# A change to a kernel

A Trainium2 kernel in raw Bass. Each change is traced through the code before it is run; then its result is given, and at the end why.

## The inputs

From the reference program:

~~~python
D_MODEL = 1024
BATCH = 1
SEQ = 2048
DEPTH = 2
DEC_BATCH = 8
DEC_SEQ = 4
PAST_LEN = 4096
PAGE_SIZE = 128
HEAD_DIM = 128
H_A = 4
H_B = 4
H_C = 4
H_D = 4
W_A = H_A * HEAD_DIM
W_B = H_B * HEAD_DIM
W_C = H_C * HEAD_DIM
W_D = H_D * HEAD_DIM
CONV_W = 4
CHUNK = 64
Q_BLOCK = 128
D_BRANCHES = ((128, 1), (512, 4), (2048, 16))
D_WIN_MAX = 2048
RET_DECAY_EXP0 = 5.0
ALIBI_MAX_BIAS = 8.0
FORGET_BIAS_INIT = 3.0
EPS = 1e-6
N_EVEN = (DEPTH + 1) // 2
N_ODD = DEPTH // 2
EVEN_SPLITS = (W_A, W_A, W_A, W_A, H_A, H_A, W_B, W_B, W_B, W_B)
ODD_SPLITS = (W_C, W_C, W_C, W_C, H_C, W_D, W_D, W_D, W_D)
EVEN_IN = 4 * W_A + 2 * H_A + 4 * W_B
ODD_IN = 4 * W_C + H_C + 4 * W_D
kernel_name = 'hybrid_deltanet_retention_fox_dilated_step'
F32 = jnp.float32
~~~

The reference program's inputs, by name, type and shape:

~~~text
x_prompt: float32 [1, 2048, 1024]
x_sample: float32 [8, 4, 1024]
cache_fox_k: float32 [320, 1, 128, 4, 128]
cache_fox_v: float32 [320, 1, 128, 4, 128]
cache_fox_logf: float32 [320, 1, 128, 4]
page_table: int32 [8, 32]
cache_win_k: float32 [1, 8, 2048, 4, 128]
cache_win_v: float32 [1, 8, 2048, 4, 128]
state_delta: float32 [1, 8, 4, 128, 128]
state_delta_conv: float32 [1, 8, 3, 1536]
state_ret: float32 [1, 8, 4, 128, 128]
norm_even: float32 [1, 1024]
w_in_even: float32 [1, 1024, 4104]
conv_w: float32 [1, 4, 1536]
a_log: float32 [1, 4]
dt_bias: float32 [1, 4]
a_norm: float32 [1, 128]
b_norm: float32 [1, 512]
w_out_even: float32 [1, 1024, 1024]
norm_odd: float32 [1, 1024]
w_in_odd: float32 [1, 1024, 4100]
c_q_norm: float32 [1, 128]
c_k_norm: float32 [1, 128]
f_bias: float32 [1, 4]
d_q_norm: float32 [1, 128]
d_k_norm: float32 [1, 128]
w_out_odd: float32 [1, 1024, 1024]
~~~

## The kernel

This version passes the check below. Parts that the changes do not touch are left out, as marked.

~~~python
from contextlib import ExitStack
import numpy as np
import concourse.bass as bass
from concourse import mybir
from concourse.alu_op_type import AluOpType as ALU
F32 = mybir.dt.float32
I32 = mybir.dt.int32
ACT = mybir.ActivationFunctionType
X = mybir.AxisListType.X
P = 128
D_MODEL = 1024
KT = D_MODEL // P
# ... lines 13 to 21 left out
HD = H * P
G = 4
PAGE = 128
NPG = 32
NPHYS = 320
WBUF = 2048
WT = 7
# ... lines 29 to 36 left out
def shape_constants():
# ... lines 38 to 61 left out
    c["page_reset"] = np.broadcast_to((np.arange(H * NPG) % NPG != 0)[None, :], (P, H * NPG))
# ... lines 63 to 89 left out
    for h in range(H):
# ... lines 91 to 95 left out
        ds = s[None, :] - s[:, None]
        ret[h, :TS, 258:290] = np.where(same & (ds >= 0), np.exp(np.maximum(ds, 0) * lg[h]) * SCALE, 0)
# ... lines 98 to 108 left out
def repeat(ap, axis, n):
    ap = ap.unsqueeze(axis)
    shape = list(ap.shape)
    shape[axis] = n
    return ap.broadcast_to(shape)
def clear(nc, sems):
    with nc.Block() as block:
        @block.gpsimd
        def _(pool):
            for s in sems:
                pool.sem_clear(s)
class Chip:
    pass
def load_tokens(nc, k, io):
    with ExitStack() as c:
        sem = lambda n: c.enter_context(nc.semaphore(n))
        const_loaded, vec_loaded = sem("const_loaded"), sem("vec_loaded")
        x_loaded = [sem("x_loaded0"), sem("x_loaded1")]
        rows_loaded, rows_turned, rows_copied = sem("rows_loaded"), sem("rows_turned"), sem("rows_copied")
        x_turned, left_copied, right_copied = sem("x_turned"), sem("left_copied"), sem("right_copied")
# ... lines 129 to 131 left out
        vectors = [(k.g_even, io.norm_even[0].rearrange("(k p) -> p k", p=P)),
# ... lines 133 to 139 left out
                   (k.pages, io.page_table.rearrange("b n -> (b n)").unsqueeze(0))]
# ... lines 141 to 188 left out
    clear(nc, [const_loaded, vec_loaded, *x_loaded, rows_loaded, rows_turned, rows_copied, x_turned, left_copied, right_copied])
def token_norms(nc, k, layer):
    with ExitStack() as c:
        sem = lambda n: c.enter_context(nc.semaphore(f"{n}_{layer}"))
        squared, summed, logged, rooted = sem("squared"), sem("summed"), sem("logged"), sem("rooted")
# ... lines 194 to 215 left out
    clear(nc, [squared, summed, logged, rooted])
def row_gates_even(nc, k, io):
    with ExitStack() as c:
        sem = lambda n: c.enter_context(nc.semaphore(n))
        w_loaded, w_zero, w_scaled = sem("gw_loaded"), sem("gw_zero"), sem("gw_scaled")
        row_ready, row_taken = sem("row_ready"), sem("row_taken")
        a_step, d_step = sem("gate_act"), sem("gate_dve")
        turned, cols_ready, stored = sem("gates_turned"), sem("gate_cols"), sem("g_stored")
# ... lines 224 to 296 left out
    clear(nc, [w_loaded, w_zero, w_scaled, row_ready, row_taken, a_step, d_step, turned, cols_ready, stored])
def head_weights(k, io, branch, h, w_loaded, w_scaled):
# ... lines 299 to 302 left out
    def sync(sp):
        for m in range(4):
            sp.dma_start(k.w[:, :, m * P:(m + 1) * P], wv[:, :, bass.ds(h * P + offs[m], P)]).then_inc(w_loaded, 16)
# ... lines 306 to 310 left out
def first_weights(nc, k, io, branch):
    with nc.semaphore(f"w_loaded_{branch}0") as w_loaded, nc.semaphore(f"w_scaled_{branch}0") as w_scaled:
# ... lines 313 to 320 left out
        clear(nc, [w_loaded, w_scaled])
def project_head(nc, k, io, c, branch, h, dst):
    sem = lambda n: c.enter_context(nc.semaphore(f"{n}_{branch}"))
    w_loaded, w_scaled, proj_ready, proj_taken = sem("w_loaded"), sem("w_scaled"), sem("proj_ready"), sem("proj_taken")
# ... lines 325 to 352 left out
class Order:
    def __init__(self, eng, sem):
        self.eng, self.sem, self.n = eng, sem, 0
    def after(self, ins):
        ins.then_inc(self.sem, 1)
        self.n += 1
        self.eng.wait_ge(self.sem, self.n)
def head_A(nc, k, io, h):
    with ExitStack() as c:
        sbuf = lambda n, s: c.enter_context(nc.sbuf_tensor(n, s, F32))[:]
        sem = lambda n: c.enter_context(nc.semaphore(n))
# ... lines 364 to 391 left out
        s = {n: sem(n) for n in names}
# ... lines 393 to 397 left out
        def _(sp):
            sp.dma_start(g_row, io.scr_g[bass.ds(h, 1), :].broadcast_to([P, NT])).then_inc(s["g_loaded"], 16)
            sp.wait_ge(s["conv_out"], 1)
            for m in range(3):
                col = bass.ds(h * P + m * HD, P)
# ... lines 403 to 406 left out
            sp.dma_start(S0, io.state_delta[0, :, bass.ds(h, 1), :, :].rearrange("b o k v -> k (b o) v")).then_inc(s["s_loaded"], 16)
            sp.wait_ge(s["s_kept"], TILES)
            sp.dma_start(io.out_delta_prompt[0, 0, bass.ds(h, 1)].rearrange("o k v -> (o k) v"), S[:, TILES % 2, :]).then_inc(s["out_stored"], 16)
            sp.wait_ge(s["sn_kept"], 1)
            sp.dma_start(io.out_delta_sample[0, :, bass.ds(h, 1), :, :].rearrange("b o k v -> k (b o) v"), S0).then_inc(s["out_stored"], 16)
# ... lines 412 to 414 left out
            sp.dma_start(io.scr_o[bass.ds(h, 1)].rearrange("o p n -> (o p) n"), O).then_inc(s["out_stored"], 16)
# ... lines 416 to 547 left out
        def _(dve):
            d = Order(dve, s["dve_order"])
            for m in range(3):
                dve.memset(raw[:, m, 0:3], 0.0)
                last = dve.tensor_copy(raw[:, m, 3 + T:].rearrange("p (b r) -> p b r", r=7)[:, :, 0:3],
                                       k.conv_cols[:, bass.ds(h + m * H, 1), 0:24].rearrange("p o (b r) -> p (o b) r", r=3))
            d.after(last)
            cw = k.cw_head
            for m in range(3):
                last = dve.tensor_copy(cw[:, m, :], k.conv_cols[:, bass.ds(h + m * H, 1), 24:28].rearrange("p o r -> p (o r)"))
            d.after(last)
            d.after(dve.tensor_copy(hcol[:, 0:2, :], k.gate_cols[:, :, bass.ds(h, 1), :].rearrange("p u o t -> p u (o t)")))
# ... lines 560 to 722 left out
        def _(act):
            a = Order(act, s["act_order"])
            for b in (h, h + H):
                for dst, src in ((io.out_win_k_sample, io.cache_win_k), (io.out_win_v_sample, io.cache_win_v)):
                    act.dma_start(dst[0, bass.ds(b, 1), 0:WBUF - L].rearrange("b (g r) h d -> (b g) (r h d)", g=28),
                                  src[0, bass.ds(b, 1), L:WBUF].rearrange("b (g r) h d -> (b g) (r h d)", g=28)).then_inc(k.windows_shifted, 16)
# ... lines 729 to 767 left out
    clear(nc, w_sems + list(s.values()))
def head_B(nc, k, io, h):
    with ExitStack() as c:
        sbuf = lambda n, s: c.enter_context(nc.sbuf_tensor(n, s, F32))[:]
        sem = lambda n: c.enter_context(nc.semaphore(n))
# ... lines 773 to 786 left out
        s = {n: sem(n) for n in names}
# ... lines 788 to 790 left out
        def _(sp):
            sp.dma_start(ret, io.c_ret[bass.ds(h, 1)].rearrange("o p n -> (o p) n")).then_inc(s["ret_loaded"], 16)
            sp.dma_start(R0, io.state_ret[0, :, bass.ds(h, 1), :, :].rearrange("b o k v -> k (b o) v")).then_inc(s["r0_loaded"], 16)
# ... lines 794 to 796 left out
            sp.dma_start(io.out_ret_prompt[0, 0, bass.ds(h, 1)].rearrange("o k v -> (o k) v"), R[:, TILES % 2, :]).then_inc(s["stored_b"], 16)
            sp.wait_ge(s["rn_kept"], 1)
            sp.dma_start(io.out_ret_sample[0, :, bass.ds(h, 1), :, :].rearrange("b o k v -> k (b o) v"), R0).then_inc(s["stored_b"], 16)
            sp.wait_ge(s["post_b"], 1)
            sp.dma_start(io.scr_o[bass.ds(h + H, 1)].rearrange("o p n -> (o p) n"), O).then_inc(s["stored_b"], 16)
# ... lines 802 to 856 left out
        def _(dve):
            d = Order(dve, s["order_b"])
            dve.memset(R[:, 0, :], 0.0)
            dve.tensor_copy(bn, k.b_norm[:, bass.ds(h, 1)])
# ... lines 861 to 924 left out
    clear(nc, w_sems + list(s.values()))
def output_projection(nc, k, io, layer):
    with ExitStack() as c:
        sem = lambda n: c.enter_context(nc.semaphore(f"{n}_{layer}"))
        wout = c.enter_context(nc.sbuf_tensor(f"wout{layer}", [P, KT, D_MODEL], F32))[:]
        o = k.big[:, 0:2 * KT * CH].rearrange("p (s k n) -> p s k n", s=2, k=KT)
        wo_loaded, o_loaded = sem("wo_loaded"), [sem("o_loaded0"), sem("o_loaded1")]
        y_made, y_added = sem("y_made"), sem("y_added")
# ... lines 933 to 962 left out
    clear(nc, [wo_loaded, *o_loaded, y_made, y_added])
def row_gates_odd(nc, k, io):
    with ExitStack() as c:
        sem = lambda n: c.enter_context(nc.semaphore(n))
        w_loaded, w_scaled = sem("fw_loaded"), sem("fw_scaled")
        row_ready, row_taken = sem("f_row_ready"), sem("f_row_taken")
        a_step, d_step = sem("f_act"), sem("f_dve")
        turned, cols_ready, stored = sem("f_turned"), sem("f_cols"), sem("f_stored")
# ... lines 971 to 1027 left out
    clear(nc, [w_loaded, w_scaled, row_ready, row_taken, a_step, d_step, turned, cols_ready, stored])
def head_attention(nc, k, io, h, branch):
    with ExitStack() as c:
        sbuf = lambda n, s: c.enter_context(nc.sbuf_tensor(f"{n}{branch}", s, F32))[:]
        sem = lambda n: c.enter_context(nc.semaphore(f"{n}_{branch}"))
# ... lines 1033 to 1052 left out
        s = {n: sem(n) for n in names}
# ... lines 1054 to 1064 left out
        def _(sp):
            src = io.scr_f[bass.ds(h, 1), :].broadcast_to([P, T]) if fox else io.c_window[bass.ds(h, 1)].rearrange("o p n -> (o p) n")
# ... lines 1067 to 1071 left out
            for dst, ap in ((kout, ktok), (vout, vtok)):
                sp.dma_start(dst[:, bass.ds(h, 1), :].rearrange("(t p) o d -> p t (o d)", p=P), ap[:, 0:TILES, :]).then_inc(s["stored"], 16)
            if fox:
                for dst, ap in ((ks, ktok), (vs, vtok)):
                    sp.dma_start(dst[:, bass.ds(h, 1), :].rearrange("t o d -> t (o d)"), ap[0:TS, TILES, :]).then_inc(s["stored"], 16)
            else:
                for dst, ap in ((io.out_win_k_sample, ktok), (io.out_win_v_sample, vtok)):
                    for b in range(B):
                        sp.dma_start(dst[0, b, WBUF - L:WBUF, bass.ds(h, 1), :].rearrange("l o d -> l (o d)"), ap[b * L:(b + 1) * L, TILES, :]).then_inc(s["stored"], 16)
            sp.wait_ge(s["o_done"], TILES)
            sp.dma_start(io.scr_o[bass.ds(h + (0 if fox else H), 1)].rearrange("o p n -> (o p) n")[:, 0:T], O[:, 0:T]).then_inc(s["stored"], 16)
# ... lines 1083 to 1160 left out
        def _(dve):
# ... lines 1162 to 1179 left out
            for which, src in ((0, Q[:, 0, T:NT]), (1, Q[:, 1, T:NT]), (2, Q[:, 3, T:NT])):
                dve.tensor_copy(keep[:, which, bass.ds(h, 1), :].rearrange("p o t -> p (o t)"), src)
            dve.tensor_copy((k.foxv if fox else k.winv)[:, bass.ds(h, 1), :].rearrange("t o d -> t (o d)"), vtok[0:TS, TILES, :])
# ... lines 1183 to 1210 left out
                        dve.wait_ge(s["recip_ready"], i)
                        dve.wait_ge(s["o_made"], i)
                        dve.tensor_scalar(otok[:, (i - 1) % 2, :], k.ps[6 + (i - 1) % 2][:, 0:P], stat[:, (i - 1) % 3, 2:3], None,
                                          ALU.mult).then_inc(s["otok_ready"], 1)
                    if step == 2 and i:
                        dve.wait_ge(s["o_turned"], i)
                        dve.tensor_tensor(O[:, (i - 1) * P:i * P], k.ps[6 + (i - 1) % 2][:, P:2 * P], Q[:, 3, (i - 1) * P:i * P],
                                          ALU.mult).then_inc(s["o_done"], 1)
                if i + 2 < TILES:
                    maximum(i + 2)
        @block.scalar
        def _(act):
            act.wait_ge(w_sems[3], NC)
            act.activation(Q[:, 3, :], Q[:, 3, :], ACT.Silu).then_inc(s["gate_done"], 1)
            for m in range(2):
                act.wait_ge(w_sems[3], (m + 2) * NC)
                act.activation(squares[m], Q[:, m, :], ACT.Square).then_inc(s["sq_done"], 1)
                act.wait_ge(s["ss_done"], m + 1)
                for n in range(NC):
                    act.activation(squares[m][:, n * CH:(n + 1) * CH], k.ps[SUMS + n][:, 0:CH], ACT.Ln, bias=k.eps, scale=1.0 / P).then_inc(s["ln_done"], 1)
                act.wait_ge(s["ln_done"], (m + 1) * NC)
                act.activation(squares[m], squares[m], ACT.Exp, scale=-0.5).then_inc(s["root_done"], 1)
            def soft(i):
                n = (i + 1) * P
                act.wait_ge(s["max_ready"], i + 1)
                act.activation(slots[i % 3][:, 0:n], slots[i % 3][:, 0:n], ACT.Exp, bias=stat[:, i % 3, 0:1],
                               accum_out=stat[:, i % 3, 1:2]).then_inc(s["exp_done"], 1)
            soft(0)
            for i in range(TILES):
                if i + 1 < TILES:
                    soft(i + 1)
                for ch in range(2, n_chunks[i]):
                    at = first[i] + ch
                    n = in_chunk(i, ch) * P
                    act.wait_ge(s["wt_made"], at + 1)
                    act.copy(wt[:, at % 2, 0:n], k.ps[4 + at % 2][:, 0:n]).then_inc(s["wt_kept_s"], 1)
    clear(nc, w_sems + list(s.values()))
def sample_new_scores(nc, k, io):
    with ExitStack() as c:
        sem = lambda n: c.enter_context(nc.semaphore(n))
        prefix, dot, negated, centred = sem("new_prefix"), sem("new_dot"), sem("new_negated"), sem("new_centred")
        col = c.enter_context(nc.sbuf_tensor("newcol", [TS, H], F32))[:]
        block = c.enter_context(nc.Block())
        @block.tensor
        def _(pe):
            pe.matmul(k.ps[0][0:TS, 0:H], k.c("s_prefix")[0:TS, :], k.logf_cols[0:TS, TILES, :], start=True, stop=True).then_inc(prefix, 1)
            for f, keep in enumerate((k.foxs, k.wins)):
                for hh in range(H):
                    last = pe.matmul(k.ps[1 + f][0:TS, hh * TS:(hh + 1) * TS], keep[:, 1, hh, :], keep[:, 0, hh, :], start=True, stop=True)
                last.then_inc(dot, 1)
        @block.vector
        def _(dve):
            dve.memset(k.sc_all[:, :, :], -BIG)
            dve.memset(k.qpad[:, :, :, :], 0.0)
            dve.wait_ge(prefix, 1)
            dve.tensor_scalar(col, k.ps[0][0:TS, 0:H], -1.0, None, ALU.mult).then_inc(negated, 1)
            dve.wait_ge(dot, 2)
            dve.wait_ge(negated, 1)
            dve.tensor_tensor(k.snew[:, 0], k.ps[1][0:TS, 0:P].rearrange("p (h t) -> p h t", h=H), repeat(col, 2, TS), ALU.add).then_inc(centred, 1)
            dve.wait_ge(centred, 1)
            dve.tensor_tensor(k.snew[:, 0], k.snew[:, 0], repeat(k.c("s_bias")[0:TS, :], 1, H), ALU.add)
            dve.tensor_tensor(k.snew[:, 1], k.ps[2][0:TS, 0:P].rearrange("p (h t) -> p h t", h=H),
                              k.c("s_window")[0:TS, :].rearrange("p (h t) -> p h t", h=H), ALU.add)
    clear(nc, [prefix, dot, negated, centred])
def sample_attention(nc, k, io, b):
    with ExitStack() as c:
        sbuf = lambda n, s: c.enter_context(nc.sbuf_tensor(n, s, F32))[:]
        sem = lambda n: c.enter_context(nc.semaphore(n))
        RING = 4
        ITEMS = NPG + WT
        GR = 4 * H
        GROUPS = -(-ITEMS // G)
        FOX_GROUPS = NPG // G
        kring, kt = sbuf("kring", [P, RING, HD]), sbuf("kt", [P, 2, H, G * P])
        srow = sbuf("srow", [GR, 2, G * P])
        vwin = sbuf("vwin", [P, WT, HD])
        vslot = [k.big[:, i * HD:(i + 1) * HD] for i in range(28)] + [k.rstd[:, i * HD:(i + 1) * HD] for i in range(4)]
        pr = sbuf("pr", [P, NPG + 1 + WT + 1, GR])
        lfp = sbuf("lfp", [NPG, PAGE * H])
        lft, pre, later, fbias = [sbuf(n, [P, H * NPG]) for n in ("lft", "pre", "later", "fbias")]
# ... lines 1291 to 1297 stand in the diff
        s = {n: sem(n) for n in names}
        block = c.enter_context(nc.Block())
        sc = k.sc_all
        kf, vf = io.cache_fox_k.rearrange("n o t h d -> n t (o h d)"), io.cache_fox_v.rearrange("n o t h d -> n t (o h d)")
        lf = io.cache_fox_logf.rearrange("n o t h -> n (o t h)")
        kw, vw = (a[0].rearrange("b r h d -> b r (h d)") for a in (io.cache_win_k, io.cache_win_v))
        by_act = lambda p: p % 2 == 1 or p >= 36
        kept_by = lambda p: ("kt_kept_s" if by_act(p) else "kt_kept_v", sum(by_act(x) == by_act(p) for x in range(p + 1)))
        in_group = lambda g: min(G, ITEMS - G * g)
        parts = (slice(0, NPG + 1), slice(NPG + 1, NPG + 2 + WT))
        scores_at = (k.ps[4], k.ps[5][:, 0:WT * GR])
        small = (k.ps[6], k.ps[7])
        def window_tile(src, i):
# ... lines 1311 to 1338 stand in the diff
                pe.wait_ge(k_loaded[p % RING], 16 * (p // RING + 1))
                if p >= 2:
                    name, count = kept_by(p - 2)
                    pe.wait_ge(s[name], count)
                for hh in range(H):
                    last = pe.transpose(k.ps[p % 2][:, hh * P:(hh + 1) * P], kring[:, p % RING, hh * P:(hh + 1) * P], k.c("ident"))
                last.then_inc(s["k_turned"], 1)
            def score(g):
                for p in range(G * g, G * g + in_group(g)):
                    name, count = kept_by(p)
                    pe.wait_ge(s[name], count)
                if g == 0:
                    pe.wait_ge(s["q_ready"], 1)
                if g >= 2:
                    pe.wait_ge(s["rows_kept"], g - 1)
                n = in_group(g) * P
                for hh in range(H):
                    last = pe.matmul(k.ps[2 + g % 2][0:GR, 0:n], k.qpad[:, int(g >= FOX_GROUPS), hh, :], kt[:, g % 2, hh, 0:n],
                                     start=(hh == 0), stop=(hh == H - 1))
                last.then_inc(s["rows_made"], 1)
            def turn_scores(g):
                pe.wait_ge(s["rows_kept"], g + 1)
                f = int(g >= FOX_GROUPS)
                for i in range(in_group(g)):
                    at = GR * (G * g + i - NPG * f)
                    last = pe.transpose(scores_at[f][:, at:at + GR], srow[:, g % 2, i * P:(i + 1) * P], k.c("ident")[0:GR, 0:GR])
                last.then_inc(s["scores_turned"], 1)
            def turn_maxima(f):
                pe.wait_ge(s["max_cols"], f + 1)
                pe.transpose(small[f][0:GR, 0:P], mx[:, f, :], k.c("ident")).then_inc(s["max_turned"], 1)
            def spread_maxima(f):
                pe.wait_ge(s["max_diag"], f + 1)
                pe.matmul(small[f][:, P:P + GR], k.c("ones")[0:GR, :], mdiag[:, f, :], start=True, stop=True).then_inc(s["max_made"], 1)
            def output(f):
                pe.wait_ge(s["sums_ready"], f + 1)
                pe.matmul(k.ps[2 + f][:, 0:GR], k.c("ones"), sm[:, f, :], start=True, stop=True).then_inc(s["sums_made"], 1)
                pe.wait_ge(s["ov_ready"], f + 1)
                for hh in range(H):
                    last = pe.matmul(k.ps[4 + f][:, 0:GR], ov[:, f, hh * P:(hh + 1) * P], k.c("ident")[0:GR, 0:GR],
                                     start=(hh == 0), stop=(hh == H - 1))
                last.then_inc(s["ot_made"], 1)
            for p in range(ITEMS):
                turn_keys(p)
                if p % G == 1 and p > G:
                    score(p // G - 1)
                if p % G == 3 and p > G:
                    turn_scores(p // G - 1)
                if p == NPG + 2:
                    pe.wait_ge(s["lf_loaded"], 16 * NPG)
                    for hh in range(H):
                        last = pe.transpose(k.ps[6][:, hh * NPG:(hh + 1) * NPG], lfp.rearrange("p (t h) -> p h t", h=H)[:, hh, :], k.c("ident")[0:NPG, 0:NPG])
                    last.then_inc(s["lf_turned"], 1)
                if p == NPG + 4:
                    pe.wait_ge(s["later_ready"], 1)
                    pe.matmul(k.ps[7][:, 0:P], k.c("later"), lft, start=True, stop=False)
                    pe.matmul(k.ps[7][:, 0:P], k.c("ones"), later, start=False, stop=True).then_inc(s["fbias_made"], 1)
            score(GROUPS - 1)
            turn_scores(GROUPS - 2)
            turn_maxima(0)
# ... lines 1398 to 1405 stand in the diff
                if p == 12:
                    spread_maxima(1)
            pe.matmul(k.ps[0][0:GR, :], pr[0:TS, NPG, :], k.foxv.rearrange("t h d -> t (h d)"), start=False, stop=True).then_inc(s["pv_made"], 1)
            pe.wait_ge(s["exp_done"], 2)
            pe.wait_ge(s["vw_loaded"], 16 * WT)
            for i in range(WT):
                pe.matmul(k.ps[1][0:GR, :], pr[:, NPG + 1 + i, :], vwin[:, i, :], start=(i == 0), stop=False)
            pe.matmul(k.ps[1][0:GR, :], pr[0:TS, NPG + 1 + WT, :], k.winv.rearrange("t h d -> t (h d)"), start=False, stop=True).then_inc(s["pv_made"], 1)
            output(0)
            output(1)
        def take_keys(eng, copy, p, kept):
            g = p // G
            eng.wait_ge(s["k_turned"], p + 1)
            if g >= 2 and p % G < 2:
                eng.wait_ge(s["rows_made"], g - 1)
            copy(kt[:, g % 2, :, (p % G) * P:(p % G + 1) * P], k.ps[p % 2].rearrange("p (h t) -> p h t", h=H)).then_inc(s[kept], 1)
        @block.vector
        def _(dve):
            d = Order(dve, s["order"])
            for f, keep in enumerate((k.foxs, k.wins)):
                for hh in range(H):
                    last = dve.tensor_copy(k.qpad[:, f, hh, L * hh:L * hh + L], keep[:, 0, hh, bass.ds(b * L, L)])
            last.then_inc(s["q_ready"], 1)
            for f, blk in ((0, NPG), (1, NPG + 1 + WT)):
                dve.tensor_copy(sc[0:TS, blk, :].rearrange("p (h q) -> p h q", h=H), k.snew[:, f, :, bass.ds(b * L, L)])
            for p in range(ITEMS):
                if not by_act(p):
                    take_keys(dve, dve.tensor_copy, p, "kt_kept_v")
            dve.wait_ge(s["lf_turned"], 1)
            d.after(dve.tensor_copy(lft, k.ps[6][:, 0:P]))
            d.after(dve.tensor_tensor_scan(pre, k.c("page_reset"), lft, 0.0, ALU.mult, ALU.add))
            p3 = pre.rearrange("p (h n) -> p h n", h=H)
            dve.tensor_tensor(later.rearrange("p (h n) -> p h n", h=H), repeat(p3[:, :, NPG - 1], 2, NPG), p3, ALU.subtract).then_inc(s["later_ready"], 1)
            dve.wait_ge(s["fbias_made"], 1)
            d.after(dve.tensor_copy(fbias, k.ps[7][:, 0:P]))
            def maxima(f):
                dve.tensor_reduce(mx[:, f, :], sc[:, parts[f], :].rearrange("p n g -> p g n"), X, ALU.max).then_inc(s["max_cols"], 1)
            def shift(f):
                dve.wait_ge(s["max_turned"], f + 1)
                d.after(dve.tensor_reduce(mrow[:, f:f + 1], small[f][0:GR, 0:P], X, ALU.max))
                dve.tensor_scalar(mdiag[:, f, :], k.c("ident")[0:GR, 0:GR], mrow[:, f:f + 1], None, ALU.mult).then_inc(s["max_diag"], 1)
                dve.wait_ge(s["max_made"], f + 1)
                n = parts[f].stop - parts[f].start
                dve.tensor_tensor(pr[:, parts[f], :], sc[:, parts[f], :], repeat(small[f][:, P:P + GR], 1, n), ALU.subtract).then_inc(s["shifted"], 1)
            def sums(f):
                dve.wait_ge(s["exp_done"], f + 1)
                dve.tensor_reduce(sm[:, f, :], pr[:, parts[f], :].rearrange("p n g -> p g n"), X, ALU.add).then_inc(s["sums_ready"], 1)
            dve.wait_ge(s["scores_turned"], FOX_GROUPS)
            d.after(dve.tensor_tensor(sc[:, 0:NPG, :].rearrange("p n (h q) -> p n h q", h=H), scores_at[0].rearrange("p (n h q) -> p n h q", n=NPG, h=H),
                                      repeat(fbias.rearrange("p (h n) -> p n h", h=H), 3, L), ALU.add))
            maxima(0)
            shift(0)
            dve.wait_ge(s["scores_turned"], GROUPS)
            d.after(dve.tensor_tensor(sc[:, NPG + 1:NPG + 1 + WT, :], scores_at[1].rearrange("p (n g) -> p n g", n=WT),
                                      k.c("window_past").rearrange("p (n g) -> p n g", n=WT), ALU.add))
            maxima(1)
            shift(1)
            sums(0)
            sums(1)
            for f in range(2):
                dve.wait_ge(s["pv_made"], f + 1)
                dve.tensor_tensor(ov[:, f, :], k.ps[f][0:GR, :], k.c("head_cols")[0:GR, :], ALU.mult).then_inc(s["ov_ready"], 1)
            for f, keep in enumerate((k.foxs, k.wins)):
                dve.wait_ge(s["sums_made"], f + 1)
                d.after(dve.reciprocal(rs[:, f, :], k.ps[2 + f][:, 0:GR]))
                dve.wait_ge(s["ot_made"], f + 1)
                d.after(dve.tensor_tensor(res[:, f, :], k.ps[4 + f][:, 0:GR], rs[:, f, :], ALU.mult))
                dve.tensor_tensor(k.osample[:, f * H:(f + 1) * H, bass.ds(b * L, L)], res[:, f, :].rearrange("p (h q) -> p h q", h=H),
                                  keep[:, 2, :, bass.ds(b * L, L)], ALU.mult)
        @block.scalar
        def _(act):
            def take_scores(g):
                act.wait_ge(s["rows_made"], g + 1)
                if g >= 2:
# ... lines 1480 to 1495 stand in the diff
            @block.sync
            def _(sp):
                sp.dma_start(io.scr_o[:, :, T:NT].rearrange("k p n -> p k n"), k.osample).then_inc(stored, 16)
                sp.wait_ge(stored, 16)
        clear(nc, [stored])
def write_tokens(nc, k, io):
    with ExitStack() as c:
        sem = lambda n: c.enter_context(nc.semaphore(n))
        turned, left, right, stored = sem("y_turned"), sem("y_left"), sem("y_right"), [sem("y_stored0"), sem("y_stored1")]
        row = c.enter_context(nc.sbuf_tensor("yrow", [P, 2, D_MODEL], F32))
        block = c.enter_context(nc.Block())
        @block.tensor
        def _(pe):
            for t in range(TILES + 1):
                n = P if t < TILES else TS
                for half, taken in ((0, left), (1, right)):
                    if t >= 2:
                        pe.wait_ge(taken, t - 1)
                    for j in range(4):
                        last = pe.transpose(k.ps[half + 2 * (t % 2)][0:n, j * P:(j + 1) * P], k.xT[:, 4 * half + j, t * P:t * P + n], k.c("ident"))
                    last.then_inc(turned, 1)
        @block.vector
        def _(dve):
            for t in range(TILES + 1):
                n = P if t < TILES else TS
                dve.wait_ge(turned, 2 * t + 1)
                if t >= 2:
                    dve.wait_ge(stored[t % 2], 16 * (t // 2))
                dve.tensor_copy(row[0:n, t % 2, 0:512], k.ps[2 * (t % 2)][0:n, :]).then_inc(left, 1)
        @block.scalar
        def _(act):
            for t in range(TILES + 1):
                n = P if t < TILES else TS
                act.wait_ge(turned, 2 * t + 2)
                if t >= 2:
                    act.wait_ge(stored[t % 2], 16 * (t // 2))
                act.copy(row[0:n, t % 2, 512:1024], k.ps[1 + 2 * (t % 2)][0:n, :]).then_inc(right, 1)
        @block.sync
        def _(sp):
            for t in range(TILES + 1):
                n = P if t < TILES else TS
                sp.wait_ge(left, t + 1)
                sp.wait_ge(right, t + 1)
                dst = io.out_y_prompt[0, t * P:t * P + n, :] if t < TILES else io.out_y_sample.rearrange("b l d -> (b l) d")
                sp.dma_start(dst, row[0:n, t % 2, :]).then_inc(stored[t % 2], 16)
            sp.wait_ge(stored[0], 16 * 9)
            sp.wait_ge(stored[1], 16 * 8)
def build(nc, io, const_names, stop=99):
    with ExitStack() as c:
        sb = lambda n, s, dt=F32: c.enter_context(nc.sbuf_tensor(n, s, dt))[:]
        k = Chip()
        width = io.c_pack.shape[1]
        k.xT, k.rstd = sb("xT", [P, KT, NT]), sb("rstd", [P, NT])
        k.pack = sb("pack", [P, width])
        k.c = lambda n: k.pack[:, const_names[n][0]:const_names[n][0] + const_names[n][1]]
        k.big = sb("big", [P, 4 * NT + KT * 4 * P + NT])
        k.qkvz = k.big[:, 0:4 * NT].rearrange("p (m n) -> p m n", m=4)
        k.w = k.big[:, 4 * NT:4 * NT + KT * 4 * P].rearrange("p (k n) -> p k n", k=KT)
        k.qd = k.big[:, 4 * NT + KT * 4 * P:]
        k.conv_cols, k.cw_head = sb("conv_cols", [P, 12, 28]), sb("cw_head", [P, 3, 4])
        k.gate_cols, k.logf_cols = sb("gate_cols", [P, 2, H, TILES + 1]), sb("logf_cols", [P, TILES + 1, H])
        k.g_even, k.g_odd, k.b_norm = sb("g_even", [P, KT]), sb("g_odd", [P, KT]), sb("b_norm", [P, H])
        k.vec, k.small, k.pages = sb("vec", [P, 5]), sb("small", [36, 4]), sb("pages", [1, B * NPG], I32)
        k.eps, k.one, k.zero = sb("eps", [P, 1]), sb("one", [P, 1]), sb("zero", [P, 324])
        k.ps4 = c.enter_context(nc.psum_tensor("ps0123", [P, 4 * 512], F32))[:]
        k.ps = [k.ps4[:, i * 512:(i + 1) * 512] for i in range(4)]
        k.ps += [c.enter_context(nc.psum_tensor(f"ps{i}", [P, 512], F32))[:] for i in range(4, 8)]
        with nc.semaphore("windows_shifted") as windows_shifted:
            k.windows_shifted = windows_shifted
            with nc.Block() as block:
                @block.vector
                def _(dve):
                    dve.memset(k.eps, EPS)
                    dve.memset(k.one, 1.0)
                    dve.memset(k.zero, 0.0)
                    dve.memset(k.small, 0.0)
            with nc.allow_non_contiguous_dma(reason="a few thousand single words, once"):
                load_tokens(nc, k, io)
            token_norms(nc, k, 0)
            row_gates_even(nc, k, io)
# ... lines 1576 to 1598 left out
            if stop > 6:
                k.qpad = sb("qpad", [P, 2, H, 4 * H])
                k.sc_all = sb("sc_all", [P, NPG + 1 + WT + 1, 4 * H])
# ... lines 1602 to 1699 left out
~~~

## The check

Each version is built for the chip and then run in the instruction-level simulator with its race detector on. The run must end, and the outputs must be finite and agree with the reference within bounds. A version can fail by a data race, a semaphore race, a deadlock, NaN or inf, wrong values, a read of memory that it has not written, or a refusal by the build. The simulator fills memory that was never written with NaN and refuses most reads of bytes that still belong to an earlier tile.

## Change 1, to the kernel above

~~~diff
--- before.py
+++ after.py
@@ -1291,7 +1291,9 @@
         mx, sm, mrow, mdiag, rs = sbuf("mx", [P, 2, GR]), sbuf("sm", [P, 2, GR]), sbuf("mrow", [GR, 2]), sbuf("mdiag", [GR, 2, GR]), sbuf("rs", [P, 2, GR])
         ov, res = srow, sbuf("res", [P, 2, GR])
         k_loaded = [sem(f"k_loaded{i}") for i in range(RING)]
-        names = ["v_loaded", "vw_loaded", "lf_loaded", "k_turned", "kt_kept_v", "kt_kept_s", "rows_made", "rows_kept",
+        VG = 8
+        v_loaded = [sem(f"v_loaded{i}") for i in range(NPG // VG)]
+        names = ["vw_loaded", "lf_loaded", "k_turned", "kt_kept_v", "kt_kept_s", "rows_made", "rows_kept",
                  "scores_turned", "q_ready", "lf_turned", "later_ready", "fbias_made", "max_cols", "max_turned",
                  "max_diag", "max_made", "shifted", "exp_done", "sums_ready", "sums_made", "pv_made", "ov_ready", "ot_made",
                  "order"]
@@ -1311,28 +1313,19 @@
             if i < 3:
                 return src[bass.ds(b, 1), 512 * i:512 * (i + 1), :].rearrange("o (g r) c -> (o g) r c", r=16)[:, 0:4, :]
             return src[bass.ds(b, 1), 1536 + P * (i - 3):1536 + P * (i - 2), :].rearrange("o r c -> (o r) c")
+        def page_of(eng, p):
+            return eng.value_load(k.pages[0:1, bass.ds(b * NPG + p, 1)], min_val=0, max_val=NPHYS - 1)
         @block.sync
         def _(sp):
-            def page_of(p):
-                return sp.value_load(k.pages[0:1, bass.ds(b * NPG + p, 1)], min_val=0, max_val=NPHYS - 1)
-            def values(p):
-                if p < NPG:
-                    sp.dma_start(vslot[p], vf[bass.ds(page_of(p), 1)].rearrange("o t c -> (o t) c")).then_inc(s["v_loaded"], 16)
-                else:
-                    sp.dma_start(vwin[:, p - NPG, :], window_tile(vw, p - NPG)).then_inc(s["vw_loaded"], 16)
             for p in range(ITEMS):
                 if p >= RING:
                     sp.wait_ge(s["k_turned"], p - RING + 1)
                 if p < NPG:
-                    page = page_of(p)
+                    page = page_of(sp, p)
                     sp.dma_start(kring[:, p % RING, :], kf[bass.ds(page, 1)].rearrange("o t c -> (o t) c")).then_inc(k_loaded[p % RING], 16)
                     sp.dma_start(lfp[p:p + 1, :], lf[bass.ds(page, 1), :]).then_inc(s["lf_loaded"], 16)
                 else:
                     sp.dma_start(kring[:, p % RING, :], window_tile(kw, p - NPG)).then_inc(k_loaded[p % RING], 16)
-                if p >= RING:
-                    values(p - RING)
-            for p in range(ITEMS - RING, ITEMS):
-                values(p)
         @block.tensor
         def _(pe):
             def turn_keys(p):
@@ -1398,8 +1391,9 @@
             turn_scores(GROUPS - 1)
             spread_maxima(0)
             pe.wait_ge(s["exp_done"], 1)
-            pe.wait_ge(s["v_loaded"], 16 * NPG)
             for p in range(NPG):
+                if p % VG == 0:
+                    pe.wait_ge(v_loaded[p // VG], 16 * VG)
                 pe.matmul(k.ps[0][0:GR, :], pr[:, p, :], vslot[p], start=(p == 0), stop=False)
                 if p == 6:
                     turn_maxima(1)
@@ -1480,16 +1474,25 @@
                     act.wait_ge(s["scores_turned"], g - 1)
                 n = in_group(g) * P
                 act.copy(srow[:, g % 2, 0:n], k.ps[2 + g % 2][0:GR, 0:n]).then_inc(s["rows_kept"], 1)
+            def values(p):
+                if p < NPG:
+                    act.dma_start(vslot[p], vf[bass.ds(page_of(act, p), 1)].rearrange("o t c -> (o t) c")).then_inc(v_loaded[p // VG], 16)
+                else:
+                    act.dma_start(vwin[:, p - NPG, :], window_tile(vw, p - NPG)).then_inc(s["vw_loaded"], 16)
             for p in range(ITEMS):
                 if by_act(p):
                     take_keys(act, act.copy, p, "kt_kept_s")
+                if p >= RING:
+                    values(p - RING)
+            for p in range(ITEMS - RING, ITEMS):
+                values(p)
                 if p % G == 1 and p > G:
                     take_scores(p // G - 1)
             take_scores(GROUPS - 1)
             for f in range(2):
                 act.wait_ge(s["shifted"], f + 1)
                 act.activation(pr[:, parts[f], :], pr[:, parts[f], :], ACT.Exp).then_inc(s["exp_done"], 1)
-    clear(nc, k_loaded + list(s.values()))
+    clear(nc, k_loaded + v_loaded + list(s.values()))
 def store_sample_heads(nc, k, io):
     with nc.semaphore("sample_stored") as stored:
         with nc.Block() as block:
~~~

### Trace

1. The diff, hunk by hunk.
   - Names: `"v_loaded"` leaves `names`. `VG = 8` and a list `v_loaded` of NPG // VG = 4 semaphores arrive.
   - Sync: `page_of(eng, p)` moves out of the block and takes an engine. `values` and its calls leave sync, so SP now issues only `kring` and `lfp` loads.
   - Tensor: one wait for 16 * NPG becomes four waits, `pe.wait_ge(v_loaded[p // VG], 16 * VG)`, one every eighth page.
   - Scalar: `values(p)` is defined on `act`. The loop gets `values(p - RING)`, and a second loop `for p in range(ITEMS - RING, ITEMS)` goes in ahead of the existing `if p % G == 1 and p > G: take_scores(p // G - 1)`.
   - Clear: the `v_loaded` list is added to the cleared semaphores.

2. Constants. NPG = 32 and WT = 7, so ITEMS = 39. G = 4 gives GROUPS = ceil(39 / 4) = 10, FOX_GROUPS = 8, RING = 4. ITEMS - RING = 35.

3. The value semaphores. Pages 0..7 each add 16 to `v_loaded[0]`, so it ends at 128, and the wait asks for 16 * 8 = 128. Pages 24..31 do the same for `v_loaded[3]`. Can the wait pass before all eight have landed? 128 is the whole sum of that semaphore's increments, so every engine of every DMA must have posted. The Trainium skill's page on DMA warns that an intermediate count says nothing about which bytes landed; here only the full total is waited for. `vw_loaded` still reaches 16 * 7 and is waited for at `16 * WT`. Both are sound.

4. The new issuing engine. `act.dma_start` targets SBUF slots of `k.big`, `k.rstd` and `vwin`, from DRAM, with no cast and no transpose. ACT already issues a DMA in `head_A` (`act.dma_start(dst[0, ...`), and the skill's DMA page counts ACT among the HWDGE issuers. `page_of(act, p)` reads `k.pages`, whose load is listed in `load_tokens`, long before this block. The operands look legal.

5. Waits that left with the sync calls. `values(p - RING)` used to follow `sp.wait_ge(s["k_turned"], p - RING + 1)`. Does any value slot depend on that wait? `vslot` and `vwin` are separate from `kring`, each slot is written once per call, and the only printed readers in this block are PE's matmuls, which wait on `v_loaded` or `vw_loaded`. Nothing printed needs the removed order.

6. The scalar loop, read with its new indentation. After the change the lines run:
   - `for p in range(ITEMS):` with body `if by_act(p): take_keys(...)` and `if p >= RING: values(p - RING)`.
   - `for p in range(ITEMS - RING, ITEMS):` with body `values(p)` and then `if p % G == 1 and p > G: take_scores(p // G - 1)`.
   - `take_scores(GROUPS - 1)`.
   
   The `if p % G == 1` line is unchanged and stands 16 columns in, so it now belongs to the second loop, which runs p = 35, 36, 37, 38. Only 37 has 37 % 4 == 1, giving `take_scores(8)`. The closing line gives `take_scores(9)`. Earlier the first loop met p = 5, 9, 13, ..., 37 and called groups 0 to 8. Are groups 0 to 7 now taken anywhere else? The only printed increment of `rows_kept` is `act.copy(srow[:, g % 2, 0:n], ...).then_inc(s["rows_kept"], 1)` in `take_scores`, and DVE never writes `srow` as scores in its printed stream. So eight copies are gone, and ACT makes none before the first loop is over.

7. PE against that, from the start.
   - p = 0..4: `turn_keys` waits on `k_loaded` and, from p = 2, on the copy of p - 2. DVE keeps even p and ACT odd p (`by_act` is `p % 2 == 1 or p >= 36`), and these proceed.
   - p = 5: `turn_keys(5)`, then `score(0)`. It waits for keys 0..3 and `q_ready`, all of which come, and `rows_made` becomes 1.
   - p = 6: `turn_keys(6)` only.
   - p = 7: `turn_keys(7)` needs `kept_by(5)`, which is `kt_kept_s` at 3 (p = 1, 3, 5); ACT supplies it. `k_turned` becomes 8. Then 7 % 4 == 3 and 7 > 4, so `turn_scores(0)` runs `pe.wait_ge(s["rows_kept"], 1)`. `rows_kept` is 0.

8. Can ACT reach a `take_scores` while PE stands there? At p = 7 ACT waits for `k_turned` >= 8, which holds, copies, and issues `values(3)`. At p = 8 it only issues `values(4)`. At p = 9 `take_keys` waits for `k_turned` >= 10. `k_turned` is 8, and only PE's `turn_keys(8)` and `turn_keys(9)` could raise it; both come after the blocked `turn_scores(0)` in PE's stream. ACT therefore never leaves the first loop, and the second loop's `take_scores(8)` is out of reach.

9. The other engines. DVE at p = 8 waits for `k_turned` >= 9. SP at p = 11 needs k_turned >= 8 and passes; at p = 12 it needs 9 and stops. GpSimd has no printed part in this block. No engine left can raise `rows_kept` or `k_turned`. The cycle is PE on `rows_kept`, ACT on `k_turned`.

10. Could something else fail sooner? Up to PE's p = 7 the kept waits on `kt` and PS banks 0 and 1 are those of the passing version, and `score(0)` writes `k.ps[2]`, which no engine then reads. The new value DMAs land in slots no printed instruction touches before the stall. The semaphore list grows by three names net, to 32 in this block, against the 256 on the core, of which some are reserved; the total live count cannot be formed. No earlier data race or refusal shows in the printed lines.

11. Weighing. The move of the value loads is in itself sound, with full-count waits. The fault is that the inserted second loop captures the `take_scores` condition, so the first score group is never copied out. PE halts at p = 7 of the first sample call and ACT at p = 9 on every schedule, since no timing can supply the missing increment. The forecast is a deadlock, certain rather than possible, and ahead of any wrong value that missing groups could give.

Verdict before the run: it deadlocks (chance of passing: 2 in 100).

### Result

The version deadlocked.

~~~text
DeadlockException: Deadlock detected!
simulate(): machine quiescent with 13 timeline(s) still parked — deadlock:
  Core 0: ACT waits for PE, PE waits for ACT.
  The program has branches, so an instruction said to be still to come may never run.
  Core 0: ACT is stuck at I-8619 (EventSemaphore, just before kernel.py:1415): k_turned (Sem161) is 8 and must be >= 10. PE I-7907 (Matmult, kernel.py:1337) adds 1 on each pass of its loop, and PE is stuck in that loop at I-7959; 38 more instructions would add to it.
  Core 0: PE is stuck at I-7959 (Matmult, kernel.py:1357): rows_kept (Sem157) is 0 and must be >= 1. ACT I-9233 (TensorCopy, kernel.py:1476) would add 1, but comes 201 instructions after I-8619, where ACT is stuck; 1 more instruction would add to it.
  Core 0: SP is stuck at I-10305 (FusedRegOps, just before kernel.py:1317): k_turned (Sem161) is 8 and must be >= 9. PE I-7907 (Matmult, kernel.py:1337) adds 1 on each pass of its loop, and PE is stuck in that loop at I-7959; 38 more instructions would add to it.
  Core 0: PL is stuck at I-9259 (EventSemaphore, just before kernel.py:119): barrier_Pool_Activation_PE_DVE_SP_gather (Sem96) is 0 and must be >= 4. ACT I-9
~~~

## Trying a fix

Steps 6 to 9 found this: PE's line is `turn_scores(0)` with `rows_kept` 0, needing 1; ACT's is `take_keys` at p = 9 with `k_turned` 8, needing 10; SP's needs 9. The Pool line is cut. The repair must return `take_scores` to the first loop.

~~~diff
--- before.py
+++ after.py
@@ -1483,10 +1483,10 @@
                 if by_act(p):
                     take_keys(act, act.copy, p, "kt_kept_s")
+                if p % G == 1 and p > G:
+                    take_scores(p // G - 1)
                 if p >= RING:
                     values(p - RING)
             for p in range(ITEMS - RING, ITEMS):
                 values(p)
-                if p % G == 1 and p > G:
-                    take_scores(p // G - 1)
             take_scores(GROUPS - 1)
             for f in range(2):
~~~

The first loop again calls groups 0 to 8 at p = 5, 9, ..., 37, and the closing line takes group 9, so `rows_kept` reaches 10 in the passing order. Value loads add no semaphore wait to ACT; all 39 are issued before it waits for `shifted`. Each `v_loaded` totals 128 and is cleared. The remaining risk is a fault in the unprinted lines or the ACT loads that the stall hid; a pass is likely. Chance of passing: 93 in 100.

The patched version passed the check.

The run confirms that `take_scores` in the first loop lets the block finish with outputs within bounds; the patched version was not run on a chip. The patch cures the fault and keeps every moved value load and the four waits. At p = 5, 9, ..., 37 it issues ACT's value load behind that group's `take_scores` waits, so an earlier issue there is given up. No run tested the split `v_loaded` waits alone.

## Why change 1 failed

A wait for a count needs its increments from code that the issuing engine can reach without the waiter's further progress. The rule comes from the code's waits. Before the change, `take_scores` stood in the loop over `range(ITEMS)`, next to the key copies, and that protected PE's waits. A chip would hang likewise, since no engine can supply the increment; the Trainium skill's page on debugging hangs lists unsatisfiable semaphore waits as a cause.

The trace in hindsight. The forecast was right. Step 6 decided it, by reading which loop the `take_scores` condition belongs to; steps 7 and 8 then gave the pair of waits and the values that the message reports, and step 9 the count for SP. Step 11's "first sample call" is inferred, since the message names no iteration. Step 4 rests on left-out lines of `load_tokens` for the load of `k.pages`. The stall left the full-count waits of steps 3 and 5 untested; the patched version keeps the moved loads and passed the same check, which says nothing of a chip.

To carry over. When a loop is inserted in front of an existing indented statement, check which loop now owns that statement and count its trips; here the copies whose increments PE waits for fell from ten to two.
